# A change to a kernel

A Trainium2 kernel in raw Bass. Each change is traced through the code before it is run; then its result is given, and at the end why.

## The inputs

From the reference program:

~~~python
D_MODEL = 1024
BATCH = 1
SEQ = 2048
DEPTH = 2
DEC_BATCH = 8
DEC_SEQ = 8
PAST_LEN = 16384
PAGE_SIZE = 128
N_PAIRS = DEPTH // 2
GLA_HEADS = 4
GLA_DK = D_MODEL // 16
GLA_DV = D_MODEL // 8
GLA_RANK = 16
GLA_TAU = 16.0
RET_HEADS = 4
RET_DK = D_MODEL // 16
RET_DV = D_MODEL // 8
AB_CHUNK = 64
ROPE_BASE = 10000.0
GDN_HEADS = 8
GDN_DK = D_MODEL // 8
GDN_DV = D_MODEL // 8
CONV_W = 4
CONV_CH = GDN_HEADS * (2 * GDN_DK + GDN_DV)
GDN_CHUNK = 64
EPS = 1e-6
kernel_name = "hybrid_gla_retnet_gdn_adaln_step"
F32 = jnp.float32
_drawn_inputs = setup_inputs
def setup_inputs(seed: int = 0) -> dict:
    key = jax.random.key(seed)
    ks = jax.random.split(key, 24)
    nrm = jax.random.normal
    n_ab = 2 * GLA_HEADS * GLA_DK + 2 * GLA_HEADS * GLA_DV + GLA_RANK + 2 * RET_HEADS * RET_DK + 2 * RET_HEADS * RET_DV
    w_ab = GLA_HEADS * GLA_DV + RET_HEADS * RET_DV
    n_c = CONV_CH + GDN_HEADS * GDN_DV + 2 * GDN_HEADS
    w_c = GDN_HEADS * GDN_DV
    dt = jnp.exp(jax.random.uniform(ks[20], (N_PAIRS, GDN_HEADS), minval=np.log(1e-3), maxval=np.log(1e-1)))
    return {
        "x_prompt": nrm(ks[0], (BATCH, SEQ, D_MODEL), F32),
        "x_sample": nrm(ks[1], (DEC_BATCH, DEC_SEQ, D_MODEL), F32),
        "state_gla": 0.1 * nrm(ks[2], (N_PAIRS, DEC_BATCH, GLA_HEADS, GLA_DK, GLA_DV), F32),
        "state_ret": 0.1 * nrm(ks[3], (N_PAIRS, DEC_BATCH, RET_HEADS, RET_DK, RET_DV), F32),
        "state_delta": 0.1 * nrm(ks[4], (N_PAIRS, DEC_BATCH, GDN_HEADS, GDN_DK, GDN_DV), F32),
        "state_conv": nrm(ks[5], (N_PAIRS, DEC_BATCH, CONV_W - 1, CONV_CH), F32),
        "c_prompt": nrm(ks[6], (BATCH, D_MODEL), F32),
        "c_sample": nrm(ks[7], (DEC_BATCH, D_MODEL), F32),
        "w_ada": nrm(ks[8], (DEPTH, D_MODEL, 3 * D_MODEL), F32) * D_MODEL ** -0.5,
        "b_ada": 0.02 * nrm(ks[9], (DEPTH, 3 * D_MODEL), F32),
        "g_pre": 1.0 + 0.02 * nrm(ks[10], (DEPTH, D_MODEL), F32),
        "g_post": 1.0 + 0.02 * nrm(ks[11], (DEPTH, D_MODEL), F32),
        "w_in_ab": nrm(ks[12], (N_PAIRS, D_MODEL, n_ab), F32) * D_MODEL ** -0.5,
        "w_gla_gate_up": nrm(ks[13], (N_PAIRS, GLA_RANK, GLA_HEADS * GLA_DK), F32) * GLA_RANK ** -0.5,
        "b_gla_gate": 0.1 * nrm(ks[14], (N_PAIRS, GLA_HEADS * GLA_DK), F32),
        "g_norm_gla": 1.0 + 0.02 * nrm(ks[15], (N_PAIRS, GLA_DV), F32),
        "g_norm_ret": 1.0 + 0.02 * nrm(ks[16], (N_PAIRS, RET_DV), F32),
        "w_out_ab": nrm(ks[17], (N_PAIRS, w_ab, D_MODEL), F32) * w_ab ** -0.5,
        "w_in_c": nrm(ks[18], (N_PAIRS, D_MODEL, n_c), F32) * D_MODEL ** -0.5,
        "conv_c": nrm(ks[19], (N_PAIRS, CONV_W, CONV_CH), F32) * CONV_W ** -0.5,
        "a_log_c": jnp.log(jax.random.uniform(ks[21], (N_PAIRS, GDN_HEADS), minval=1.0, maxval=16.0)),
        "dt_bias_c": dt + jnp.log(-jnp.expm1(-dt)),
        "g_norm_c": 1.0 + 0.02 * nrm(ks[22], (N_PAIRS, GDN_DV), F32),
        "w_out_c": nrm(ks[23], (N_PAIRS, w_c, D_MODEL), F32) * w_c ** -0.5,
    }
def setup_inputs(seed=0):
    import zlib
    import numpy as np
    out = dict(_drawn_inputs(seed))
    spreads = {}
    factors = {'g_post': 3.959, 'g_norm_gla': 5.89, 'g_norm_ret': 5.768, 'g_norm_c': 7.105}
    for name, (base, spread) in spreads.items():
        noise = np.random.default_rng([zlib.crc32(name.encode()), seed]).standard_normal(out[name].shape)
        drawn = base * np.exp(spread * noise) if base else spread * noise
        out[name] = __import__('jax').numpy.asarray(drawn.astype(out[name].dtype))
    for name, factor in factors.items():
        out[name] = (out[name] * factor).astype(out[name].dtype)
    return out
~~~

## The kernel

This version passes the check below. Parts that the changes do not touch are left out, as marked.

~~~python
from contextlib import ExitStack
import numpy as np
import concourse.bass as bass
from concourse import mybir
F32 = mybir.dt.float32
BF16, F16 = mybir.dt.bfloat16, mybir.dt.float16
ALU = mybir.AluOpType
ACT = mybir.ActivationFunctionType
P = 128
D = 1024
KT = D // P
BLK = 512
TPB = BLK // P
NSEQ, LSEQ = 8, 8
NS = NSEQ * LSEQ
PAST = 16384
EPS = 1e-6
H = 8
DV = 128
DKA = 64
PAIRS = H // 2
TAU = 16.0
N_AB, N_C = 3088, 4112
CONV = 4
# ... lines 25 to 28 left out
def tables(seq):
# ... lines 30 to 35 left out
    same = (r // LSEQ == c // LSEQ) & (r < NS) & (c < NS)
# ... lines 37 to 52 left out
    head = np.stack([2 * g + i // DKA for g in range(2)], 1)
# ... lines 54 to 79 left out
class Phase:
# ... lines 81 to 83 left out
    def sb(self, name, shape, dt=F32):
        return self.stack.enter_context(self.nc.sbuf_tensor(f"{self.name}_{name}", shape, dt))
    def banks(self, names):
        return [self.stack.enter_context(self.nc.psum_tensor(f"{self.name}_{n}", [P, 512], F32)) for n in names]
# ... lines 88 to 97 left out
class Steps:
# ... lines 99 to 102 left out
    def link(self, ins, tick=None):
        ins.then_inc(self.sem, 1)
        self.k += 1
        self.eng.wait_ge(self.sem, self.base + self.k)
        if tick:
            self.eng.sem_inc(tick, 1)
    def close(self, per_turn):
        assert self.k == per_turn, (self.k, per_turn)
def wait(eng, sem, value):
    if not (isinstance(value, int) and value <= 0):
        eng.wait_ge(sem, value)
def wait_apart(eng, sem, value, tick):
    wait(eng, sem, value)
    eng.sem_inc(tick, 1)
def load_tables(eng, sem, dst, names, table_d):
    at = 0
    for n in names:
        c0, w = TABLE[n]
        eng.dma_start(dst[:, at:at + w], table_d[:, c0:c0 + w]).then_inc(sem, 16)
        at += w
def table_views(dst, names):
    at, out = 0, {}
# ... lines 125 to 134 left out
class Cond:
    RING, CH = 3, 6
# ... lines 137 to 139 left out
        self.ident, self.sel, self.sel_s = ident, sel, sel_s
# ... lines 141 to 143 left out
        self.small_in, self.mm, self.chain, self.mod_ready = s("c_small_in"), s("c_mm"), s("c_chain"), s("c_mod_ready")
# ... lines 145 to 149 left out
        src = self.io["w_ada"][self.layer].rearrange("(k p) n -> p k n", p=P)[:, :, n * 512:(n + 1) * 512]
# ... lines 151 to 158 left out
        before = [j for j in range(n) if self.psM[j] is self.psM[n]]
# ... lines 160 to 165 left out
    def add(self, dve, n):
        part, cols = self.mod[:, n * 512:(n + 1) * 512], slice((n % 2) * 512, (n % 2 + 1) * 512)
# ... lines 168 to 174 left out
        if n < 4:
            dve.scalar_tensor_tensor(part, part, 1.0, self.gpre[:, cols], ALU.add, ALU.mult).then_inc(self.mod_ready, 1)
        else:
            dve.tensor_tensor(part, part, self.gpost[:, cols], ALU.mult).then_inc(self.mod_ready, 1)
# ... lines 179 to 195 left out
    def gates(self, act):
        for j in range(4):
            act.wait_ge(self.spread, j + 1)
            dst, rows = (self.gp, P) if j < 2 else (self.gs, NS)
            act.activation(dst[:, (j % 2) * 512:(j % 2 + 1) * 512], self.psG[j][0:rows, :], ACT.Copy).then_inc(self.gate_ready, 1)
# ... lines 201 to 205 left out
class Prep:
    def __init__(self, nc, ph, layer, x_prompt, x_sample, modT, ident, nt, pst):
        self.nc, self.layer, self.xp, self.xs, self.modT, self.ident, self.nt = nc, layer, x_prompt, x_sample, modT, ident, nt
# ... lines 209 to 220 left out
        self.sq, self.msd, self.rsd, self.xnd, self.tr = s("square"), s("mean_square"), s("rstd"), s("normed"), s("x_turned")
# ... lines 222 to 225 left out
        src = self.xp[bass.ts(t, P), :] if n == P else self.xs
        sp.dma_start(self.x[par][0:n, :], src).then_inc(self.x_in[par], 16)
    def square(self, act, t, par, half, n, junk=None):
        act.wait_ge(self.x_in[par], 16 * (half + 1))
        if junk is None:
            wait(act, self.tr, t)
            junk = self.xn
        act.activation(junk[0:n, :], self.x[par][0:n, :], ACT.Square, accum_out=self.ss[0:n, par:par + 1]).then_inc(self.sq, 1)
    def first_square(self, act, t):
        self.square(act, t, t % 2, t // 2, P, self.room[:, 2 * t:2 * t + 2, :].rearrange("p k n -> p (k n)"))
    def rstd(self, pool, t, par, n):
        wait_apart(pool, self.sq, t + 1, self.tick)
# ... lines 238 to 240 left out
    def norm(self, dve, t, par, n):
        dve.wait_ge(self.rsd, t + 1)
        wait(dve, self.tr, t)
        dve.tensor_scalar(self.xn[0:n, :], self.x[par][0:n, :], self.rs[0:n, par:par + 1], None, ALU.mult).then_inc(self.xnd, 1)
    def turn(self, pe, t, n):
        pe.wait_ge(self.xnd, t + 1)
        wait(pe, self.hf_a, t)
        wait(pe, self.hf_v, t)
# ... lines 249 to 251 left out
    def raw_low(self, act, t):
        act.wait_ge(self.tr, t + 1)
        dst = self.room_next[:, 0:4, t * P:(t + 1) * P]
        act.activation(dst, self.pst[0][:].rearrange("p (k n) -> p k n", n=P), ACT.Copy).then_inc(self.hf_a, 1)
    def raw_high(self, dve, t):
        dve.wait_ge(self.tr, t + 1)
        dst = self.room_next[:, 4:8, t * P:(t + 1) * P]
        dve.tensor_copy(dst, self.pst[1][:].rearrange("p (k n) -> p k n", n=P)).then_inc(self.hf_v, 1)
    def first_low(self, act, modT_ready, m_a, m_v, hi):
# ... lines 261 to 267 left out
        def upper(k):
            act.wait_ge(m_v if k % 2 else m_a, k // 2 + 1)
            act.activation(self.h[0][:, k, :], raw[:, k, :], ACT.Copy).then_inc(hi, 1)
# ... lines 271 to 276 left out
        act.sem_inc(self.hi_done, TPB)
    def first_high(self, dve, modT_ready, m_v, hi, lo_p, lo_v):
# ... lines 279 to 293 left out
        dve.sem_inc(self.lo_done, TPB)
        dve.sem_inc(self.h_ready, 1)
# ... lines 296 to 299 left out
    def modulate_low(self, act, t):
        act.wait_ge(self.tr, t + 1)
        wait(act, self.lo_done, t)
# ... lines 303 to 307 left out
    def modulate_high(self, dve, t):
        dve.wait_ge(self.tr, t + 1)
        wait(dve, self.lo_done, t)
# ... lines 311 to 315 left out
    def modulate_sample(self, dve, chain, t):
        dve.wait_ge(self.tr, t + 1)
        wait(dve, self.lo_done, t)
        m = self.modT
        for k in range(KT):
            src = self.pst[k // 4][:, (k % 4) * P:(k % 4) * P + NS].rearrange("p (s l) -> p s l", l=LSEQ)
            dst = self.hf[:, k, 0:NS].rearrange("p (s l) -> p s l", l=LSEQ)
            last = dve.tensor_tensor(dst, src, bc(m[:, self.layer, 8 + k, 1:9].unsqueeze(2), [P, NSEQ, LSEQ]), ALU.mult)
        chain.link(last)
        for k in range(KT):
            dst = self.hf[:, k, 0:NS].rearrange("p (s l) -> p s l", l=LSEQ)
            last = dve.tensor_tensor(dst, dst, bc(m[:, self.layer, k, 1:9].unsqueeze(2), [P, NSEQ, LSEQ]), ALU.add)
        last.then_inc(self.hf_v, 1)
    def split_hi(self, act, t, low, col, n, copied):
        act.wait_ge(self.hf_a, low)
        act.wait_ge(self.hf_v, t + 1)
        wait(act, self.h_ready, copied)
        act.activation(self.hN[0][:, :, col:col + n], self.hf[:, :, 0:n], ACT.Copy).then_inc(self.hi_done, 1)
# ... lines 334 to 337 left out
    def copy(self, dve, tiles_done, pe_sem, pe_value, n):
        dve.wait_ge(self.lo_done, tiles_done)
        wait(dve, pe_sem, pe_value)
# ... lines 341 to 343 left out
class Weights:
    def __init__(self, nc, ph, src, units, slots, stage=None, place=None):
        self.src, self.units, self.slots = src.rearrange("(k p) n -> p k n", p=P), units, slots
# ... lines 347 to 352 left out
    def load(self, eng, u):
        if u < len(self.units):
            c0, m = self.units[u]
            wait(eng, self.lo_done, u - self.slots + 1)
            eng.dma_start(self.stage[u % self.slots][:, :, 0:m], self.src[:, :, c0:c0 + m]).then_inc(self.stage_in[u % self.slots], 16)
    def hi(self, act, u):
        self.load(act, u + self.slots - 1)
        if u < len(self.units):
            c0, m = self.units[u]
            act.wait_ge(self.stage_in[u % self.slots], 16 * (u // self.slots + 1))
            act.activation(self.place(0, c0, m), self.stage[u % self.slots][:, :, 0:m], ACT.Copy).then_inc(self.hi_done, 1)
# ... lines 364 to 379 left out
def phase_in_ab(nc, io, modT, seq):
    ph = Phase(nc, "inab")
    nb, nt = seq // BLK, seq // P
# ... lines 383 to 399 left out
    RING = 4
    bank = ph.banks([f"b{i}" for i in range(RING)])
# ... lines 402 to 447 left out
    def _(sp):
# ... lines 449 to 469 left out
        sp.sem_inc(u_free, 1)
        sp.sem_inc(r_free, 1)
        for n in range(4):
            sp.sem_inc(vz_out[n], 16)
        def outputs(b, n, tiles, next_loads):
# ... lines 475 to 490 left out
            sp.sem_inc(u_free, 1)
# ... lines 492 to 496 left out
            sp.sem_inc(r_free, 1)
            next_x(2)
            for j in range(4 * tiles):
# ... lines 500 to 502 left out
                dst = io["v0" if i < 2 else "z0"]
# ... lines 504 to 547 left out
    def _(act):
# ... lines 549 to 551 left out
        act.activation(cT[:], bank[3][:, 0:KT * C9].rearrange("p (k c) -> p k c", c=C9), ACT.Copy).then_inc(cT_ready, 1)
# ... lines 553 to 569 left out
        act.sem_inc(evac, RING)
        chain = Steps(act, act_chain)
        def groups(b, n, next_square, first=False):
# ... lines 573 to 575 left out
            for g in range(15 + 4 * ((n + P - 1) // P)):
                src = bank[g % RING]
                ready(g)
                if g == 0:
                    wait(act, centred, b)
                    wait(act, decays, b)
                    act.activation(glr[:, 0:n], src[0:16, 0:n], ACT.Copy).then_inc(evac, 1)
                elif g < 5:
                    if g == 1:
                        act.wait_ge(u_free, b + 1)
                    act.activation(u[:, g - 1, 0:n], src[:, 0:n], ACT.Copy).then_inc(evac, 1)
                elif g < 7:
                    act.activation(y[:, g - 5, 0:n], src[:, 0:n], ACT.Identity, bias=bgu[:, g - 5:g - 4]).then_inc(evac, 1)
                elif g < 11:
                    if g == 7:
                        act.wait_ge(r_free, b + 1)
                    act.activation(r[:, g - 7, 0:n], src[:, 0:n], ACT.Copy).then_inc(evac, 1)
                elif g < 15:
                    act.wait_ge(u_done, b + 1)
                    act.activation(rs[:, g - 11, 0:n], src[:, 0:n], ACT.Copy).then_inc(evac, 1)
                else:
# ... lines 597 to 599 left out
                    act.activation(vz[0:rows, j % 4, :], src[0:rows, :], ACT.Copy if i < 2 else ACT.Silu).then_inc(evac, 1)
# ... lines 601 to 605 left out
                if g == 9:
                    act.wait_ge(centred, b + 1)
                    wait(act, r_done, b)
# ... lines 609 to 649 left out
        chain = Steps(dve, dve_chain)
# ... lines 651 to 710 left out
    def _(pe):
        pe.wait_ge(first_in, 16 * len(first_names))
        pe.wait_ge(silu, 1)
        for k in range(KT):
            last = nc.tensor.transpose(bank[3][:, k * C9:(k + 1) * C9], c_silu[:, k * P:(k + 1) * P], tv["ident"][0:C9, 0:C9])
# ... lines 716 to 731 left out
        def groups(b, n, next_tiles):
            pe.wait_ge(prep.h_ready, b + 1)
            rows = min(n, P)
            for g in range(15 + 4 * ((n + P - 1) // P)):
                dst = bank[g % RING]
                before = g if g >= RING else RING - G + max(j for j in range(G) if j % RING == g)
                pe.wait_ge(evac, b * G + before + 1)
                if g < 5 or 7 <= g < 11:
# ... lines 740 to 742 left out
                    last = product(nc, dst[0:m, 0:n], lambda e, k: w_chan[e][:, k, at:at + m], lambda e, k: prep.h[e][:, k, 0:n])
                elif g < 7:
                    if g == 5:
                        pe.wait_ge(evac, RING + b * G + 1)
                    last = nc.tensor.matmul(dst[:, 0:n], wgu[:, (g - 5) * P:(g - 4) * P], glr[:, 0:n], start=True, stop=True)
                elif g < 15:
                    if g == 11:
                        pe.wait_ge(evac, RING + b * G + 11)
                    last = nc.tensor.matmul(dst[:, 0:n], tv["swap"], r[:, g - 11, 0:n], start=True, stop=True)
                else:
                    i, tc = divmod(g - 15, (n + P - 1) // P)
                    need(9 + 4 * i + 3)
                    last = product(nc, dst[0:rows, :], lambda e, k: prep.h[e][:, k, tc * P:tc * P + rows],
                                   lambda e, k: w_tok[e][:, i, k, :])
                last.then_inc(mm, 1)
                for tc, (t, r_) in enumerate(next_tiles):
# ... lines 759 to 765 left out
class Finish:
    def __init__(self, nc, ph, banks, w_src, stage, dst_p, dst_s):
# ... lines 768 to 780 left out
        self.yp, self.sq, self.ms1, self.ms2, self.rsd = s("projected"), s("y_square"), s("y_sum"), s("y_mean"), s("y_rstd")
# ... lines 782 to 784 left out
        src = src_p[bass.ts(t, P), :] if n == P else src_s
        sp.dma_start(self.x[par][0:n, :], src).then_inc(self.x_in[par], 16)
    def store(self, sp, t, par, n):
        sp.wait_ge(self.done, t + 1)
        dst = self.dst_p[bass.ts(t, P), :] if n == P else self.dst_s
        sp.dma_start(dst, self.x[par][0:n, :]).then_inc(self.out[par], 16)
    def project(self, pe, t, n, half, heads=range(H)):
        if 0 in heads:
            wait(pe, self.gated, t)
        for h in heads:
            for i, (a, b) in enumerate(PASSES):
# ... lines 796 to 800 left out
    def square(self, act, t, n, half):
        act.wait_ge(self.yp, 2 * t + half + 1)
        wait(act, self.ms1, t)
        act.activation(self.junk[0:n, half, :], self.banks[half][0:n, :], ACT.Square, accum_out=self.ss[0:n, half:half + 1]).then_inc(self.sq, 1)
    def rstd(self, pool, t, n):
        pool.wait_ge(self.sq, 2 * t + 2)
# ... lines 807 to 810 left out
        wait(pool, self.gated, t)
        pool.tensor_tensor(self.rs[0:n, :], self.ms[0:n, 1:2], self.mhalf[0:n, 0:1], ALU.pow).then_inc(self.rsd, 1)
    def gated_add(self, dve, t, par, half, n):
        dve.wait_ge(self.rsd, t + 1)
        wait(dve, self.done, t)
        dve.wait_ge(self.x_in[par], 16 * (half + 1))
        for i in range(2):
            c = slice(i * 512, (i + 1) * 512)
# ... lines 819 to 822 left out
def phase_mix_ab(nc, io, seq):
    ph = Phase(nc, "mixab")
    nt = seq // P
    names = ["ident", "incl", "incl_s", "seq", "sel", "sel_s"]
# ... lines 827 to 829 left out
    qk = [ph.sb(f"qk{i}", [P, 8, P]) for i in range(2)]
    v = [ph.sb(f"v{i}", [P, H, DV]) for i in range(2)]
    z = [ph.sb(f"z{i}", [P, H, DV]) for i in range(2)]
    dec = [ph.sb(f"dec{i}", [P, 8]) for i in range(2)]
    ktok = ph.sb("ktok", [P, PAIRS, P])
    sc = [ph.sb(f"sc{i}", [P, PAIRS, P]) for i in range(2)]
    S = ph.sb("S", [P, PAIRS, DV])
    S1 = ph.sb("S1", [P, PAIRS, DV])
    U = ph.sb("U", [P, PAIRS, DV])
    st = ph.sb("st", [P, H, 6])
    mv = ph.sb("mv", [P, H, 2])
    msq = ph.sb("msq", [P, H])
    mse = ph.sb("mse", [P, H])
# ... lines 843 to 853 stand in the diff
    dve_chain = s("dve_chain")
    sm_in, sm_out = s("sm_in"), s("sm_out")
# ... lines 856 to 863 stand in the diff
    mod = ph.sb("mod", [C9, 3 * D])
# ... lines 865 to 871 stand in the diff
    def state_rows(name, pair, sample):
        kind, h0 = (("gla", 2 * pair) if pair < 2 else ("ret", 2 * pair - 4))
        a = io[f"{name}_{kind}" if name == "state" else f"{kind}_{name}"]
        if sample:
            a = a if name == "state" else a[0]
            return a[:, h0:h0 + 2].rearrange("s h k v -> (h k) s v")
        return a[0, 0, h0:h0 + 2].rearrange("h k v -> (h k) v")
    def load_tile(sp, t, par, n):
        tok = bass.ts(t, P) if n == P else slice(seq, seq + NS)
        sp.dma_start(qk[par][:, :, 0:n], io["qk0"][:, :, tok].rearrange("g p n -> p g n")).then_inc(tile_in[par], 16)
        sp.dma_start(v[par][0:n], io["v0"][tok, :].rearrange("n (h d) -> n h d", h=H)).then_inc(tile_in[par], 16)
        sp.dma_start(z[par][0:n], io["z0"][tok, :].rearrange("n (h d) -> n h d", h=H)).then_inc(tile_in[par], 16)
        if n == P:
            sp.dma_start(dec[par][:], io["dec0"][:, bass.ds(t, 1), :].rearrange("p o c -> p (o c)")).then_inc(tile_in[par], 16)
        else:
            sp.dma_start(dec_s[:], io["dec0_s"]).then_inc(tile_in[par], 16)
    @block.sync
    def _(sp):
# ... lines 890 to 899 left out
        def turn(t, par, half, n, n2):
            if n2:
                sp.wait_ge(kv_done, t + 1)
                sp.wait_ge(on_ready, t + 1)
                sp.wait_ge(state_ready, t + 1)
# ... lines 905 to 912 left out
        for p in range(PAIRS):
            sp.dma_start(Ss[p][:], state_rows("state", p, True)).then_inc(sm_in, 16)
# ... lines 915 to 922 left out
        sp.wait_ge(state_ready, nt)
        for p in range(PAIRS):
            sp.dma_start(state_rows("prompt", p, False), S[:, p, :]).then_inc(sm_out, 16)
        sp.dma_start(fin.gate[0:NS, :], io["gate_s"][0]).then_inc(gate_in, 16)
        for p in range(PAIRS):
            sp.wait_ge(state_ready, nt + p + 1)
            sp.dma_start(state_rows("sample", p, True), Ss[p][:]).then_inc(sm_out, 16)
            if p == PAIRS - 2:
# ... lines 931 to 933 left out
        sp.wait_ge(fin.out[1], 16 * (nt // 2))
        sp.wait_ge(sm_out, 32 * PAIRS)
        sp.wait_ge(cond.out, 32)
    @block.gpsimd
    def _(pool):
# ... lines 939 to 944 stand in the diff
            wait_apart(pool, var_ready, t + 1, fin.tick)
            pool.tensor_scalar(mse[0:n, :], msq[0:n, :], EPS, None, ALU.add).then_inc(mean_eps, 1)
            pool.wait_ge(mean_eps, t + 1)
            wait(pool, on_ready, t)
            pool.tensor_tensor(rs[0:n, :], mse[0:n, :], fin.mhalf[0:n, :], ALU.pow).then_inc(rs_ready, 1)
# ... lines 950 to 963 left out
    def _(act):
        act.wait_ge(tile_in[0], 64)
        for unit in range(fin.weights.slots - 1):
            fin.weights.load(act, unit)
        def ktok_copy(t, n):
            act.wait_ge(turned, t + 1)
            wait(act, kv_done, t)
            act.activation(ktok[0:n], kv0[0:n, :].rearrange("p (g c) -> p g c", g=PAIRS), ACT.Copy).then_inc(ktok_ready, 1)
        def oT_copy(t, n):
            act.wait_ge(o_turned, t + 1)
            wait(act, fin.yp, 2 * t)
            for i in range(2):
                last = act.activation(fin.oT_hi[:, 4 * i:4 * i + 4, 0:n], turned_o(i, n), ACT.Copy, scale=gn[:, i:i + 1])
# ... lines 977 to 998 left out
            tile(t)
        fin.square(act, nt - 2, P, 1)
        oT_copy(nt - 1, P)
        cond.load(act, 3)
        fin.square(act, nt - 1, P, 0)
# ... lines 1004 to 1014 stand in the diff
        cond.gates(act)
        fin.square(act, nt, NS, 0)
        fin.square(act, nt, NS, 1)
    @block.vector
    def _(dve):
        dve.wait_ge(tab_in, 16 * len(names))
        dve.wait_ge(init, 1)
        chain = Steps(dve, dve_chain)
        def mask(t):
            dve.wait_ge(scored, t + 1)
            wait(dve, o_done, t)
            for e in range(2):
                b4 = sbank[e][:].rearrange("p (g c) -> p g c", g=PAIRS)
                for r0 in (0, DKA):
                    rows = slice(r0, r0 + DKA)
                    last = dve.tensor_tensor(sc[e][rows, :, r0:P], b4[rows, :, r0:P],
                                             bc(tv["incl"][rows, r0:P].unsqueeze(1), [DKA, PAIRS, P - r0]), ALU.mult)
            last.then_inc(masked, 1)
        def decay_in(t, par, half):
            dve.wait_ge(tile_in[par], 64 * (half + 1))
            wait(dve, state_ready, t)
            wait(dve, o_done, t)
            dve.tensor_tensor(S1[:], S[:], bc(dec[par][:, 0:4].unsqueeze(2), [P, PAIRS, DV]), ALU.mult).then_inc(s1_ready, 1)
        def head(src, h):
            return src[h % 2][:].rearrange("p (g c) -> p g c", g=PAIRS)[:, h // 2, :]
        def stats(t, n, src):
            for h in range(H):
                last = dve.bn_stats(st[0:n, h, :], src(h))
            chain.link(last, tick=fin.tick)
            for h in range(H):
                last = dve.bn_aggr(mv[0:n, h, :], st[0:n, h, :])
            chain.link(last)
            wait(dve, mean_eps, t)
            chain.link(dve.tensor_tensor(msq[0:n, 0:4], mv[0:n, 0:4, 0], mv[0:n, 0:4, 0], ALU.mult))
            dve.tensor_tensor(msq[0:n, 0:4], msq[0:n, 0:4], mv[0:n, 0:4, 1], ALU.add)
            dve.tensor_copy(msq[0:n, 4:8], mv[0:n, 4:8, 1]).then_inc(var_ready, 1)
        def norm_gate(t, par, n, src):
            dve.wait_ge(rs_ready, t + 1)
            wait(dve, o_turned, t)
            for h in range(4):
                dve.scalar_tensor_tensor(on[0:n, h, :], src(h), rs[0:n, h:h + 1], z[par][0:n, h, :], ALU.mult, ALU.mult)
            for h in range(4, H):
                last = dve.tensor_scalar(on[0:n, h, :], src(h), mv[0:n, h, 0:1], rs[0:n, h:h + 1], ALU.subtract, ALU.mult)
            chain.link(last)
# ... lines 1059 to 1070 stand in the diff
            for i in range(2):
                last = dve.scalar_tensor_tensor(fin.oT_lo[:, 4 * i:4 * i + 4, 0:n], turned_o(i, n), gn[:, i:i + 1],
                                                fin.oT_hi[:, 4 * i:4 * i + 4, 0:n], ALU.mult, ALU.subtract)
            last.then_inc(oT_ready, 1)
        def tile(t, par, half):
            early = t if isinstance(t, int) else 2
# ... lines 1077 to 1083 left out
            dve.wait_ge(o_done, t + 1)
            src = lambda h: head(obank, h)
# ... lines 1086 to 1097 left out
        fin.gated_add(dve, nt - 2, 0, nt // 2 - 1, P)
        oT_rest(nt - 1, P)
        dve.wait_ge(cond.small_in, 48)
        cond.add(dve, 0)
        fin.gated_add(dve, nt - 1, 1, nt // 2 - 1, P)
        def by_sequence(p):
# ... lines 1104 to 1109 stand in the diff
            b4 = sbank[e][0:NS, 0:PAIRS * NS].rearrange("p (g c) -> p g c", g=PAIRS)
            last = dve.tensor_tensor(sc[e][0:NS, :, 0:NS], b4, bc(tv["incl_s"][0:NS, 0:NS].unsqueeze(1), [NS, PAIRS, NS]), ALU.mult)
# ... lines 1112 to 1137 stand in the diff
                by_sequence(p + 2)
                cond.add(dve, 4 + p)
        dve.wait_ge(gate_in, 32)
        fin.gated_add(dve, nt, 0, nt // 2, NS)
    @block.tensor
    def _(pe):
        pe.wait_ge(tab_in, 16 * len(names))
# ... lines 1145 to 1151 stand in the diff
        def scores(t, par):
            wait_apart(pe, oT_ready, t - 1, fin.tick)
            for p in range(PAIRS):
                for e in range(2):
                    rows = slice(e * DKA, (e + 1) * DKA)
                    for j in (0, DKA):
                        last = nc.tensor.matmul(sbank[e][j:j + DKA, p * P + j:(p + 1) * P], qk[par][rows, 4 + p, j:j + DKA],
                                                qk[par][rows, p, j:P], start=True, stop=True)
            last.then_inc(scored, 1)
        def outputs(t, par):
            pe.wait_ge(masked, t + 1)
            pe.wait_ge(s1_ready, t + 1)
            wait(pe, on_ready, t)
            dst = lambda e, p: obank[e][:, p * P:(p + 1) * P]
            for p in range(PAIRS):
                for e in range(2):
                    nc.tensor.matmul(dst(e, p), sc[e][:, p, :], v[par][:, 2 * p + e, :], start=p == 0, stop=False)
            for p in range(PAIRS):
                for e in range(2):
                    rows = slice(e * DKA, (e + 1) * DKA)
                    last = nc.tensor.matmul(dst(e, p), qk[par][rows, p, :], S1[rows, p, :], start=False, stop=p == PAIRS - 1)
# ... lines 1173 to 1181 stand in the diff
            for h in range(H):
                last = nc.tensor.transpose(sbank[h // 4][:, (h % 4) * P:(h % 4) * P + n], on[0:n, h, :], ident[0:n, 0:n])
            last.then_inc(o_turned, 1)
        def tile(t, par, half):
            early = t if isinstance(t, int) else 2
# ... lines 1187 to 1208 left out
        pe.wait_ge(state_ready, nt)
# ... lines 1210 to 1212 left out
        fin.project(pe, nt - 1, P, 1)
        q, half = qk[0], nt // 2
        turn_k(nt, 0, half, NS)
        for p in range(PAIRS):
            for e in range(2):
# ... lines 1218 to 1239 stand in the diff
        pe.wait_ge(ktok_ready, nt + 1)
        turn_o(nt, NS)
        cond.chunk(pe, 3)
        pe.wait_ge(oT_ready, nt + 1)
# ... lines 1244 to 1252 stand in the diff
            if p == 2:
                cond.turn(pe)
                cond.spread_gates(pe)
        pe.wait_ge(cond.gate_ready, 4)
        fin.project(pe, nt, NS, 0)
        fin.project(pe, nt, NS, 1)
    ph.end()
def phase_in_c(nc, io, modT, seq):
    ph = Phase(nc, "inc")
    nb, nt = seq // BLK, seq // P
    names = ["ident", "incl", "incl_s"]
# ... lines 1264 to 1273 left out
    rows = so_room[:].rearrange("p i n -> p (i n)")
# ... lines 1275 to 1277 left out
    halo_s = ph.sb("halo_s", [P, NCH, NSEQ, CONV - 1])
# ... lines 1279 to 1283 left out
    RING = 4
    bank = ph.banks([f"b{i}" for i in range(RING)])
# ... lines 1286 to 1296 left out
    prep = Prep(nc, ph, 1, io["x1"], io["x1_s"], modT, tv["ident"], nt, pst)
# ... lines 1298 to 1310 left out
    def _(sp):
# ... lines 1312 to 1321 left out
        for i in range(2):
            sp.sem_inc(so_out[i], 16)
            sp.sem_inc(z_out[i], 16)
# ... lines 1325 to 1343 left out
        for i in range(3):
            sp.dma_start(rows_s[32 * i:32 * i + 3 * NSEQ, :],
# ... lines 1346 to 1351 left out
        sp.dma_start(io["conv_sample"][0].rearrange("s j c -> (s j) c"), tail_s[0:3 * NSEQ, :]).then_inc(tail_out, 16)
# ... lines 1353 to 1389 left out
    def _(act):
# ... lines 1391 to 1393 left out
        for i in range(3):
            last = act.activation(taps[:, 8 * i:8 * i + 8, :], thirds[i][:, 0:8 * CONV].rearrange("p (c i) -> p c i", i=CONV), ACT.Copy)
# ... lines 1396 to 1405 left out
        act.sem_inc(evac, RING)
        act.sem_inc(silu_done, 2)
        def groups(b, n, next_square, first=False):
# ... lines 1409 to 1412 left out
            for g in range(NCH + 3 * ((n + P - 1) // P)):
                src = bank[g % RING]
                act.wait_ge(mm, b * G + g + 1)
                if g < NCH:
                    act.wait_ge(conv_done, NCH * b + g + 1)
                    if n == BLK:
                        act.activation(ub[g % 2][:, CONV - 1:], src[:], ACT.Copy).then_inc(evac, 1)
                    else:
                        u3 = ub[g % 2][:, 0:NSEQ * 11].rearrange("p (s j) -> p s j", j=11)
                        act.activation(u3[:, :, CONV - 1:], src[:, 0:n].rearrange("p (s j) -> p s j", j=LSEQ), ACT.Copy).then_inc(evac, 1)
                else:
# ... lines 1424 to 1428 left out
                    else:
                        act.activation(ab[0:r, bass.ds(b * TPB + tc, 1), :].rearrange("p o c -> p (o c)"), src[0:r, 0:16], ACT.Copy).then_inc(evac, 1)
# ... lines 1431 to 1452 left out
        chain = Steps(act, act_chain)
# ... lines 1454 to 1457 left out
        chain.link(act.activation(tmp[1], tmp[1], ACT.Exp, scale=-1.0))
        chain.link(act.activation(tmp[1], tmp[1], ACT.Ln, bias=1.0))
        chain.close(4)
        act.sem_inc(b_exp, 1)
        for k in range(2):
            act.wait_ge(tail_turned, k + 1)
            for i in range(6):
                src = (bank + pst)[i]
                dst = (tail_p if k == 0 else tail_s)[0:(3 if k == 0 else 3 * NSEQ), i * 512:(i + 1) * 512]
                act.activation(dst, src[0:(3 if k == 0 else 3 * NSEQ), :], ACT.Copy).then_inc(tail_ready, 1)
# ... lines 1468 to 1470 left out
    def _(dve):
# ... lines 1472 to 1479 left out
        dve.sem_inc(conv_done, 2)
        chain = Steps(dve, dve_chain)
        LINKS = 5 * NCH
        def work(b, n, next_tiles):
            chain.turn(LINKS * b if n == BLK else LINKS * b + 1)
            for c in range(NCH):
                dve.wait_ge(evac, RING + b * G + c + 1)
                u_, a_ = ub[c % 2], acc[c % 2]
                if n == BLK:
                    win = lambda i: u_[:, i:i + BLK]
                    a_v, head, tail, h_ = a_[:], u_[:, 0:CONV - 1], u_[:, BLK:], halo[:, c, :]
                else:
# ... lines 1492 to 1494 left out
                    head, tail, h_ = u3[:, :, 0:CONV - 1], u3[:, :, LSEQ:], halo_s[:, c]
# ... lines 1496 to 1541 left out
    def _(pe):
        pe.wait_ge(tab_in, 16 * len(names))
        ident = tv["ident"]
# ... lines 1545 to 1558 left out
        def groups(b, n, next_tiles):
            pe.wait_ge(prep.h_ready, b + 1)
            for g in range(NCH + 3 * ((n + P - 1) // P)):
                dst = bank[g % RING]
# ... lines 1563 to 1608 left out
def phase_mix_c(nc, io, seq):
    ph = Phase(nc, "mixc")
    nt = seq // P
# ... lines 1612 to 1614 left out
    ident = tv["ident"]
# ... lines 1616 to 1621 left out
    ktok = [ph.sb(f"ktok{i}", [P, H, P]) for i in range(2)]
# ... lines 1623 to 1638 left out
    A0, A1, B0, B1, C0, C1, y0, y1 = ph.banks(["A0", "A1", "B0", "B1", "C0", "C1", "y0", "y1"])
# ... lines 1640 to 1646 left out
    Ss = ph.sb("Ss", [P, H, NSEQ, DV])
    s = ph.sem
    tab_in, gate_in, gn_in, oT_hi, init = s("tab_in"), s("gate_in"), s("gn_in"), s("oT_hi"), s("init")
    tile_in, rows_in, z_in = ([s(f"{n}{i}") for i in range(2)] for n in ("tile_in", "rows_in", "z_in"))
    k_turned, q_turned, v_turned, k_sq, q_sq = s("k_turned"), s("q_turned"), s("v_turned"), s("k_square"), s("q_square")
    ktok_ready, v_ready, k_eps, k_rs, k_rs2, wk_ready, ik_ready = (s(n) for n in (
# ... lines 1653 to 1660 left out
    r_mm, o1_mm, x_ready, o1_ready, v_mm, vn_ready, vd_ready, o2_mm, s_mm, o_ready, state_ready = (s(n) for n in (
        "r_mm", "o1_mm", "x_ready", "o1_ready", "v_mm", "vn_ready", "vd_ready", "o2_mm", "s_mm", "o_ready", "state_ready"))
    o_sq, so_ready, on_ready, o_turned, oT_ready, pool_chain = (s(n) for n in (
# ... lines 1664 to 1679 left out
    def nth(t, g, per=1, k=0):
# ... lines 1681 to 1688 left out
    def _(sp):
        def columns(t, n):
            return bass.ts(t, P) if n == P else slice(seq, seq + NS)
        def load_tile(t, par, n):
            sp.dma_start(qkv[par][:, :, 0:n], io["qkv1"][:, :, columns(t, n)].rearrange("c p n -> p c n")).then_inc(tile_in[par], 16)
            sp.dma_start(col[par][0:n, :], io["col1"][columns(t, n), :]).then_inc(tile_in[par], 16)
# ... lines 1695 to 1701 left out
        sp.wait_ge(tile_in[0], 32)
# ... lines 1703 to 1717 left out
        def next_z(t, par, n):
            sp.wait_ge(on_ready, nth(t - 1, 1))
# ... lines 1720 to 1726 left out
        for h in range(H):
            sp.dma_start(Ss[:, h], io["state_delta"][:, h].rearrange("s k v -> k s v")).then_inc(s_in, 16)
# ... lines 1729 to 1740 left out
        sp.wait_ge(state_ready, nth(nt - 1, 1))
# ... lines 1742 to 1745 left out
        for h in range(H):
            sp.wait_ge(state_ready, 2 * nt + h + 1)
            sp.dma_start(io["delta_sample"][0][:, h].rearrange("s k v -> k s v"), Ss[:, h]).then_inc(s_out, 16)
# ... lines 1749 to 1753 left out
    def _(pool):
# ... lines 1755 to 1757 left out
        pool.memset(S[:], 0.0).then_inc(init, 1)
        pool.wait_ge(fin.half_set, 2)
        pool.wait_ge(tab_in, 16 * len(names))
        chain = Steps(pool, pool_chain)
        def decay_logs(t, par, half, n, neg):
            pool.wait_ge(tile_in[par], 32 * (half + 1))
# ... lines 1764 to 1785 left out
        def decayed_values(t, par):
            for g in GRP:
                pool.wait_ge(vn_ready, nth(t, g))
                pool.tensor_tensor(vd[:, gs(g), :], vn[:, gs(g), :], bc(seg[par][:, gs(g), P - 1:P], [P, 4, DV]), ALU.mult).then_inc(vd_ready, 1)
# ... lines 1790 to 1799 left out
        def out_norms(t, n, base):
            chain.turn(base)
            for g in GRP:
# ... lines 1803 to 1810 left out
                pool.tensor_scalar(so[0:n, c], tq[3][0:n, c], DV ** -0.5, None, ALU.mult).then_inc(so_ready, 1)
# ... lines 1812 to 1816 left out
        def body(t, par, base, next_half, x_half, n2=P):
# ... lines 1818 to 1849 left out
    def _(act):
        act.dma_start(qkv[0][:], io["qkv1"][:, :, 0:P].rearrange("c p n -> p c n")).then_inc(tile_in[0], 16)
        act.dma_start(col[0][:], io["col1"][0:P, :]).then_inc(tile_in[0], 16)
        def weights_hi(units):
            for u in units:
                act.wait_ge(fin.weights.stage_in[u], 16)
                act.activation(fin.weights.w[0][:, :, u * P:(u + 1) * P], fin.weights.stage[u][:], ACT.Copy).then_inc(fin.weights.hi_done, 1)
        def last_decay(t, par, half, n):
            act.wait_ge(rows_in[par], 16 * (half + 1))
            if not isinstance(t, int) or t >= 2:
                act.wait_ge(state_ready, nth(t - 2, 1))
# ... lines 1861 to 1873 left out
        def key_copy(t, par, n, g):
            act.activation(ktok[par][0:n, gs(g), :], B[g][0:n], ACT.Copy).then_inc(ktok_ready, 1)
        def query_squares(t, n):
            wait(act, rq_eps, t)
# ... lines 1878 to 1888 left out
        def evacuate(t, k, g, halves, widths):
# ... lines 1890 to 1892 left out
            if not final or w == LEVELS[-1]:
                act.activation(blocks(T[HALF[0], gs(g), :], w, 0), blocks(LT[g][0][HALF[0]], w, 0), ACT.Copy).then_inc(t_lo, 1)
# ... lines 1895 to 1907 left out
        def across(t):
            act.wait_ge(y64_mm, t + 1)
            act.activation(Y64[HALF[1]], L64Y[HALF[1]], ACT.Copy, scale=-1.0).then_inc(y64_ready, 1)
# ... lines 1911 to 1929 left out
        def oT_copy(t, n):
            for g in GRP:
                act.wait_ge(o_turned, nth(t, g))
                act.activation(fin.oT_hi[:, gs(g), 0:n], yv[g][:, :, 0:n], ACT.Copy, scale=gn[:, 0:1]).then_inc(oT_hi, 1)
        def body(t, par, next_half, n2=P):
# ... lines 1935 to 1977 left out
        act.wait_ge(on_ready, nth(nt - 1, 1))
        for g in GRP:
            act.wait_ge(rt_mm, g + 1)
            act.activation(rt(g), A[g], ACT.Copy).then_inc(rt_ready, 1)
# ... lines 1982 to 1990 left out
    def _(dve):
        dve.wait_ge(tab_in, 16 * len(names))
        dve.wait_ge(init, 1)
# ... lines 1994 to 2071 left out
        def state(t, par):
            for g in GRP:
# ... lines 2074 to 2076 left out
                last.then_inc(state_ready, 1)
        def gate(t, par, half, n):
            dve.wait_ge(z_in[par], 16 * (half + 1))
            for g in GRP:
# ... lines 2081 to 2083 left out
                last.then_inc(on_ready, 1)
# ... lines 2085 to 2089 left out
        def gated(t, n, i):
            if i == 0:
                dve.wait_ge(fin.rsd, t + 1)
                wait(dve, fin.done, t)
# ... lines 2094 to 2097 left out
        def body(t, par, z_half, n2=P):
# ... lines 2099 to 2127 left out
        chain = Steps(dve, dve_chain)
# ... lines 2129 to 2144 left out
        dve.sem_inc(ekl_ready, 1)
        dve.wait_ge(s_in, 16 * H)
        def by_sequence(h):
            if h >= 2:
                dve.wait_ge(s_mm, 2 * nt + h - 1)
            dve.tensor_tensor(vdm[h % 2], bc(vd[0:NS, h:h + 1, :], [NS, NSEQ, DV]), bc(tv["seq"][0:NS, :].unsqueeze(2), [NS, NSEQ, DV]),
                              ALU.mult).then_inc(vdm_ready, 1)
# ... lines 2152 to 2155 left out
        for h in range(H):
# ... lines 2157 to 2163 left out
            last.then_inc(state_ready, 1)
# ... lines 2165 to 2171 left out
    def _(pe):
# ... lines 2173 to 2176 left out
        def turn_k(t, par, half, n, g):
            pe.wait_ge(tile_in[par], 32 * (half + 1))
# ... lines 2179 to 2184 left out
        def grams(t, par, n):
            for g in GRP:
                pe.wait_ge(ktok_ready, nth(t, g))
# ... lines 2188 to 2190 left out
        def turn_v(t, par, n):
            for g in GRP:
                wait(pe, o1_ready, nth(t - 1, g) if not isinstance(t, int) or t else 0)
# ... lines 2194 to 2208 left out
        def turn_o(t, n):
            wait(pe, fin.gated, t)
            for g in GRP:
                pe.wait_ge(on_ready, nth(t, g))
# ... lines 2213 to 2250 left out
        def levels(t, halves, widths, beside):
            if t:
                pe.wait_ge(o_ready, nth(t - 1, 1))
                pe.wait_ge(state_ready, nth(t - 1, 1))
# ... lines 2255 to 2311 left out
        def body(t):
# ... lines 2313 to 2329 left out
            if t >= 1:
                wait(pe, fin.weights.lo_done, UNITS)
# ... lines 2332 to 2344 left out
        pe.wait_ge(init, 1)
# ... lines 2346 to 2357 left out
        for g in GRP:
            for i, h in heads(g):
                dst = A[g][:, i, :].rearrange("p (e n) -> p e n", e=2)
# ... lines 2361 to 2383 left out
        for h in range(H):
            pe.wait_ge(vdm_ready, h + 1)
            if h >= 2:
                pe.wait_ge(state_ready, 2 * nt + h - 1)
# ... lines 2388 to 2393 left out
        for part in range(4):
# ... lines 2395 to 2437 left out
~~~

## The check

Each version is built for the chip and then run in the instruction-level simulator with its race detector on. The run must end, and the outputs must be finite and agree with the reference within bounds. A version can fail by a data race, a semaphore race, a deadlock, NaN or inf, wrong values, a read of memory that it has not written, or a refusal by the build. The simulator fills memory that was never written with NaN and refuses most reads of bytes that still belong to an earlier tile.

## Change 1, to the kernel above

~~~diff
--- before.py
+++ after.py
@@ -843,11 +843,11 @@
     rs = ph.sb("rs", [P, H])
     on = ph.sb("on", [P, H, DV])
     b_even, b_odd, o_even, o_odd, kv0, kv1, y0, y1 = ph.banks(["be", "bo", "oe", "oo", "kv0", "kv1", "y0", "y1"])
-    sbank, obank, kvbank = (b_even, b_odd), (o_even, o_odd), (kv0, kv1)
+    sbank, obank = (b_even, b_odd), (o_even, o_odd)
     s = ph.sem
     tab_in, gate_in, gn_in, oT_hi = s("tab_in"), s("gate_in"), s("gn_in"), s("oT_hi")
     tile_in = [s("tile_in0"), s("tile_in1")]
-    init, start = s("init"), s("start")
+    init, within = s("init"), s("within")
     turned, ktok_ready, scored, masked, s1_ready, o_done = s("k_turned"), s("ktok_ready"), s("scored"), s("masked"), s("s1_ready"), s("o_done")
     kv_done, state_ready = s("kv_done"), s("state_ready")
     var_ready, mean_eps, rs_ready, on_ready, o_turned, oT_ready = s("var_ready"), s("mean_eps"), s("rs_ready"), s("on_ready"), s("o_turned"), s("oT_ready")
@@ -856,8 +856,10 @@
     Ss = [ph.sb(f"Ss{i}", [P, NSEQ, DV]) for i in range(PAIRS)]
     fin = Finish(nc, ph, (y0, y1), io["w_out_ab"], Ss, io["x1"], io["x1_s"])
     dec_s = ph.sb("dec_s", [P, PAIRS, NSEQ])
-    vm = [ph.sb(f"vm{i}", [NS, NSEQ, 2 * DV]) for i in range(2)]
-    oi = ph.sb("oi", [P, H, NS])
+    vm_room = [ph.sb(f"vm{i}", [P, PAIRS * 9 * NS]) for i in range(2)]
+    vm = [a[0:NS, 0:NSEQ * 2 * DV].rearrange("n (s d) -> n s d", s=NSEQ) for a in vm_room]
+    qm = vm_room[1][:].rearrange("p (g c) -> p g c", g=PAIRS)
+    qm_diag = vm_room[1][:].rearrange("p (g s c) -> p g s c", g=PAIRS, s=NSEQ)[:, :, :, 0:LSEQ]
     cT = ph.sb("cT", [P, KT, C9])
     cT_in, vm_ready = s("cT_in"), s("vm_ready")
     ring = [ph.sb(f"cw{i}", [P, KT, 512]) for i in range(Cond.RING)]
@@ -865,7 +867,7 @@
     gpre, gpost = ph.sb("gpre", [C9, D]), ph.sb("gpost", [C9, D])
     cond = Cond(nc, ph, 1, io, io["modT"], [a[:] for a in ring], mod[:], gpre[:], gpost[:], qk[1][:].rearrange("p g n -> p (g n)"),
                 z[1][0:NS].rearrange("p h d -> p (h d)"), cT, tv["ident"], tv["sel"], tv["sel_s"],
-                (kv1, o_odd, y0, y1, y0, y1), o_even, (o_odd, y0, y1, o_even))
+                (kv1, kv1, y0, y1, y0, y1), o_even, (o_odd, y0, y1, o_even))
     block = ph.block()
     def turned_o(i, n):
         return sbank[i][:].rearrange("p (g c) -> p g c", g=4)[:, :, 0:n]
@@ -939,6 +941,7 @@
         pool.memset(fin.mhalf[:], -0.5).then_inc(fin.half_set, 1)
         pool.memset(sc[0][:], 0.0)
         pool.memset(sc[1][:], 0.0)
+        pool.memset(vm_room[1][:], 0.0)
         pool.memset(S[:], 0.0).then_inc(init, 1)
         pool.wait_ge(fin.half_set, 1)
         def rstd(t, n):
@@ -1004,11 +1007,6 @@
         fin.square(act, nt - 1, P, 1)
         ktok_copy(nt, NS)
         cond.load(act, 4)
-        act.wait_ge(o_done, nt + 1)
-        oi4 = oi[:].rearrange("p (g e) n -> p g e n", e=2)
-        for e in range(2):
-            last = act.activation(oi4[:, :, e, :], sbank[e][:, 0:PAIRS * NS].rearrange("p (g n) -> p g n", n=NS), ACT.Copy)
-        last.then_inc(start, 1)
         cond.load(act, 5)
         oT_copy(nt, NS)
         cond.take(act)
@@ -1059,12 +1057,7 @@
             dve.tensor_tensor(on[0:n, 4:H, :], on[0:n, 4:H, :], z[par][0:n, 4:H, :], ALU.mult).then_inc(on_ready, 1)
         def update(t, par):
             dve.wait_ge(kv_done, t + 1)
-            for e in range(2):
-                rows = slice(e * DKA, (e + 1) * DKA)
-                for i in range(2):
-                    kv = kvbank[i][:].rearrange("p (g e d) -> p g e d", g=2, e=2)[rows, :, e, :]
-                    last = dve.tensor_tensor(U[rows, 2 * i:2 * i + 2, :], S1[rows, 2 * i:2 * i + 2, :], kv, ALU.add)
-            chain.link(last)
+            chain.link(dve.tensor_tensor(U[:], S1[:], kv1[:].rearrange("p (g d) -> p g d", g=PAIRS), ALU.add))
             dve.tensor_tensor(S[:], U[:], bc(dec[par][:, 4:8].unsqueeze(2), [P, PAIRS, DV]), ALU.mult).then_inc(state_ready, 1)
         def oT_rest(t, n):
             dve.wait_ge(oT_hi, t + 1)
@@ -1104,6 +1097,8 @@
             dve.tensor_tensor(vm[p % 2][:], bc(v[0][0:NS, 2 * p:2 * p + 2, :].rearrange("n h d -> n (h d)").unsqueeze(1), [NS, NSEQ, 2 * DV]),
                               bc(tv["seq"][0:NS, :].unsqueeze(2), [NS, NSEQ, 2 * DV]), ALU.mult).then_inc(vm_ready, 1)
         chain.turn(5 * nt)
+        dve.wait_ge(tile_in[0], 64 * (nt // 2 + 1))
+        dve.tensor_copy(qm_diag, qk[0][:, 0:PAIRS, 0:NS].rearrange("p g (s l) -> p g s l", l=LSEQ))
         dve.wait_ge(scored, nt + 1)
         dve.wait_ge(o_done, nt)
         for e in range(2):
@@ -1112,26 +1107,20 @@
         last.then_inc(masked, 1)
         cond.add(dve, 1)
         by_sequence(0)
-        by_sequence(1)
-        dve.wait_ge(start, 1)
-        chain.link(dve.tensor_tensor(oi[:], oi[:], obank[0][:].rearrange("p (h n) -> p h n", n=NS), ALU.add))
-        dve.sem_inc(s1_ready, 1)
-        dve.wait_ge(o_done, nt + 2)
-        src = lambda h: obank[1 - h // 4][0:NS, (h % 4) * DV:(h % 4 + 1) * DV]
+        dve.wait_ge(o_done, nt + 1)
+        src = lambda h: head(obank, h)[0:NS]
         stats(nt, NS, src)
         norm_gate(nt, 0, NS, src)
         cond.add(dve, 2)
         oT_rest(nt, NS)
         cond.add(dve, 3)
+        by_sequence(1)
         dve.wait_ge(sm_in, 16 * PAIRS)
         for p in range(PAIRS):
             dve.wait_ge(kv_done, nt + p + 1)
-            sv = [kv0, kv1, b_even, b_odd]
-            for i in range(4):
-                for e in range(2):
-                    rows = slice(e * DKA, (e + 1) * DKA)
-                    kv = sv[i][:].rearrange("p (s e d) -> p s e d", s=2, e=2)[rows, :, e, :]
-                    last = dve.tensor_tensor(Ss[p][rows, 2 * i:2 * i + 2, :], Ss[p][rows, 2 * i:2 * i + 2, :], kv, ALU.add)
+            for i, kv in enumerate((kv0, kv1)):
+                part = Ss[p][:, 4 * i:4 * i + 4, :]
+                last = dve.tensor_tensor(part, part, kv[:].rearrange("p (s d) -> p s d", s=4), ALU.add)
             chain.link(last)
             dve.tensor_tensor(Ss[p][:], Ss[p][:], bc(dec_s[:, p, :].unsqueeze(2), [P, NSEQ, DV]), ALU.mult).then_inc(state_ready, 1)
             if p < 2:
@@ -1145,7 +1134,7 @@
         ident = tv["ident"]
         def turn_k(t, par, half, n):
             pe.wait_ge(tile_in[par], 64 * (half + 1))
-            wait(pe, state_ready, t)
+            wait(pe, ktok_ready, t)
             for p in range(PAIRS):
                 last = nc.tensor.transpose(kv0[0:n, p * P:(p + 1) * P], qk[par][:, 4 + p, 0:n], ident)
             last.then_inc(turned, 1)
@@ -1173,9 +1162,11 @@
             last.then_inc(o_done, 1)
         def key_values(t, par):
             pe.wait_ge(ktok_ready, t + 1)
+            wait(pe, state_ready, t)
             for p in range(PAIRS):
-                last = nc.tensor.matmul(kvbank[p // 2][:, (p % 2) * 256:(p % 2 + 1) * 256], ktok[:, p, :],
-                                        v[par][:, 2 * p:2 * p + 2, :], start=True, stop=True)
+                for e in range(2):
+                    rows = slice(e * DKA, (e + 1) * DKA)
+                    last = nc.tensor.matmul(kv1[rows, p * DV:(p + 1) * DV], ktok[:, p, rows], v[par][:, 2 * p + e, :], start=True, stop=True)
             last.then_inc(kv_done, 1)
         def turn_o(t, n):
             pe.wait_ge(on_ready, t + 1)
@@ -1218,22 +1209,22 @@
                 rows = slice(e * DKA, (e + 1) * DKA)
                 last = nc.tensor.matmul(sbank[e][0:NS, p * NS:(p + 1) * NS], q[rows, 4 + p, 0:NS], q[rows, p, 0:NS], start=True, stop=True)
         last.then_inc(scored, 1)
-        pe.wait_ge(on_ready, nt)
         cond.chunk(pe, 1)
         pe.wait_ge(masked, nt + 1)
         pe.wait_ge(sm_in, 16 * PAIRS)
+        pe.wait_ge(on_ready, nt)
+        dst = lambda e, p: obank[e][0:NS, p * P:(p + 1) * P]
         for p in range(PAIRS):
             for e in range(2):
-                rows = slice(e * DKA, (e + 1) * DKA)
-                nc.tensor.matmul(obank[0][:, (2 * p + e) * NS:(2 * p + e + 1) * NS], v[0][0:NS, 2 * p + e, :], sc[e][0:NS, p, 0:NS],
-                                 start=True, stop=True)
-                for sq in range(NSEQ):
-                    last = nc.tensor.matmul(sbank[e][:, p * NS + sq * LSEQ:p * NS + (sq + 1) * LSEQ], Ss[p][rows, sq, :],
-                                            q[rows, p, sq * LSEQ:(sq + 1) * LSEQ], start=True, stop=True)
-        last.then_inc(o_done, 1)
-        pe.wait_ge(s1_ready, nt + 1)
-        for h in (4, 5, 6, 7, 0, 1, 2, 3):
-            last = nc.tensor.transpose(obank[1 - h // 4][0:NS, (h % 4) * DV:(h % 4 + 1) * DV], oi[:, h, :], ident)
+                last = nc.tensor.matmul(dst(e, p), sc[e][0:NS, p, 0:NS], v[0][0:NS, 2 * p + e, :], start=p == 0, stop=False)
+        last.then_inc(within, 1)
+        pe.wait_ge(within, 1)
+        for sq in range(NSEQ):
+            for p in range(PAIRS):
+                for e in range(2):
+                    rows = slice(e * DKA, (e + 1) * DKA)
+                    last = nc.tensor.matmul(dst(e, p), qm[rows, p, sq * NS:(sq + 1) * NS], Ss[p][rows, sq, :],
+                                            start=False, stop=sq == NSEQ - 1 and p == PAIRS - 1)
         last.then_inc(o_done, 1)
         pe.wait_ge(fin.gated, nt)
         cond.chunk(pe, 2)
@@ -1244,9 +1235,10 @@
         for p in range(PAIRS):
             pe.wait_ge(vm_ready, p + 1)
             pe.wait_ge(state_ready, nt + p)
-            sv = [kv0, kv1, b_even, b_odd]
-            for i in range(4):
-                last = nc.tensor.matmul(sv[i][:], ktok[0:NS, p, :], vm[p % 2][:, 2 * i:2 * i + 2, :], start=True, stop=True)
+            for i, kv in enumerate((kv0, kv1)):
+                for e in range(2):
+                    rows = slice(e * DKA, (e + 1) * DKA)
+                    last = nc.tensor.matmul(kv[rows, :], ktok[0:NS, p, rows], vm[p % 2][:, 4 * i:4 * i + 4, e * DV:(e + 1) * DV], start=True, stop=True)
             last.then_inc(kv_done, 1)
             if p < 2:
                 cond.chunk(pe, 4 + p)
~~~

### Trace

1. Hunks, all in `phase_mix_ab` (nt = 16, NS = 64, PAIRS = 4).
- 843: `kvbank` goes; semaphore `start` becomes `within`.
- 856: `oi` goes; `vm_room[i]` is [128, 2304] fp32; `vm`, `qm` and `qm_diag` are views of it.
- 865: the `psM` banks of Cond change `o_odd` to `kv1` for chunk 1.
- 939: Pool memset of `vm_room[1]`.
- 1004: the ACT copy into `oi` and its `o_done` wait go.
- 1059: `update` reads only `kv1`, in one add.
- 1104: a new DVE copy from `qk[0]` into `qm_diag`.
- 1112: `by_sequence(1)` moves later; stats read `obank` after `o_done >= nt+1`; the state add reads `kv0` and `kv1`.
- 1145: `turn_k` waits on `ktok_ready` in place of `state_ready`.
- 1173: `key_values` waits on `state_ready` and writes `kv1` in halves of 64 partitions.
- 1218: sample outputs accumulate in `obank`, with a `within` wait.
- 1244: sample key-value products go to `kv0` and `kv1`.

2. Views. `qm` rows are 576 wide. `qm_diag` has s = 8 and c = 72, so element (g, s, l) sits at g·576 + 72s + l. In `qm[.., p, sq*64:(sq+1)*64]` that is local column 72sq + l − 64sq = 8sq + l, which is the token's own column. For sq = 7 the columns are 504..511, inside 448..511. Block sq−1 ends at 64sq − 1, below 72sq, so it holds no foreign data. The zeros come from the memset. `vm` uses 2048 of 2304 columns. SBUF grows by 2 × 1024 bytes and loses the 2048 bytes of `oi`, so the net change is zero.

3. Is the memset ordered before its users? It carries no increment. The next Pool instruction, the memset of `S`, increments `init`. The Trainium skill, GPSIMD Engine Reference, says that core k serves its own 16 partitions and starts the next instruction once its share of the current one is finished. Both memsets span all 128 partitions, so `init` follows every core's share. DVE has `dve.wait_ge(init, 1)` at its top, ahead of the copy. PE reaches `qm` only after `masked >= 17`, which comes from DVE.

4. Is the copy into `qm_diag` ordered?
- Its source is covered by `tile_in[0] >= 64·9 = 576`, the same count `turn_k(nt, 0, 8, NS)` uses.
- It has no increment of its own. The mask `tensor_tensor` after it carries `masked`, on a queue that the PSUM page of the Trainium skill calls strict FIFO for VectorE, and PE waits on `masked >= 17` before reading `qm`.
- The mask ops read `sbank` and `tv`, not `vm_room[1]`, so no same-engine read-after-write arises.
- `by_sequence(1)` overwrites `vm_room[1]`. It comes after `o_done >= 17`, which the last `qm` matmul increments, and after several chain links. The overwrite is therefore behind both the PE reads and the copy.

5. Prompt `key_values`. `ktok[:, p, rows]` is [128, 64], and the output `kv1[rows, p*128:(p+1)*128]` starts at partition 0 or 64, which are legal column tiles. Each matmul is its own start/stop group, so clearing bits destroys no data. The row (e, k) and column (p, d) layout matches `U` and `S1`.
- Rewrite of `kv1`: for t = 1 the wait is `state_ready >= 1`, and for t = 15 it is `>= 15`. That increment follows the chained add that read `kv1`.
- Rewrite of `kv0`: `turn_k(t)` waits on `ktok_ready >= t`, the ACT copy of tile t−1, which is now the only prompt reader of `kv0`.
- Could a cycle form? `state_ready` t needs `kv_done` t from the earlier `key_values`. The `tile` bodies are left out, and the old kernel waited for the same value earlier in PE order, in `turn_k`.

6. Cond chunks on `kv1`. Chunk 0 follows `pe.wait_ge(state_ready, nt)`. Chunk 1 now shares `kv1` with chunk 0. The line `before = [j for j in range(n) if self.psM[j] is self.psM[n]]` gives [0] for n = 1; the wait built from it is left out. DVE runs `cond.add(dve, 0)` before its `scored >= 17` wait, so the add does not depend on anything after chunk 1. The removed `on_ready >= nt` wait guarded `o_odd`, and it reappears ahead of the `obank` writes. `cond.add(dve, 1)` precedes `by_sequence(0)`, whose `vm_ready` gates the p = 0 write to `kv1`.

7. Accumulation in `obank[e]`. The first group has `start=p == 0`. It clears the bits for quadrants 0–1 of each bank, and p = 1..3 then overwrite disjoint columns whose bits are clear. All 512 columns are then set, and the 64 `qm` matmuls add onto them. The result for token n is its within-sequence part plus q·Ss of its own sequence, since the other sequences meet zero columns. The old code formed the same sum, also with undecayed `Ss`.
- Do different row tiles collide in a bank? The first group uses rows 0–63 for both banks. The second uses rows 64–127 for `o_odd`. `last.then_inc(within, 1)` followed by `pe.wait_ge(within, 1)` separates the two groups. Within the second group each bank sees only one row range.
- `head(obank, h)` selects bank h%2 and block h//2, which matches `dst(e, p)` with h = 2p + e.

8. Counts. `o_done` now ends at 17, and DVE waits for 17. The mask's `o_done >= 16` wait is unchanged. The `s1_ready` increment and its wait at 17 are removed together. `within` has one increment and one wait.

9. Waits lost with the ACT block. `cond.load(act, 5)` no longer follows `o_done >= 17`. It refills ring slot 2, and the guard inside `load` is left out. Chunk 2 was issued after the `o_done` 17 increment in the old code too, so that wait never guarded the slot. `oT_copy(nt)` waits on `o_turned` itself.
- `turn_o(nt)` writes `sbank`. Its last reader is now the DVE mask, which precedes `on_ready` 17.

10. Sample state. For p = 0 PE waits on `vm_ready >= 1` and `state_ready >= 16`; `ktok_ready >= 17` earlier frees `kv0`. The operand `vm[..][:, 4i:4i+4, e*128:(e+1)*128]` has 512 columns and fills one bank on 64 partitions. For p = 1 the waits are `vm_ready >= 2`, which DVE gives before waiting on `kv_done` 17, and `state_ready >= 17`, after the adds that read both banks. `by_sequence(2)` and `by_sequence(3)` follow `kv_done` 17 and 18, which free `vm[0]` and `vm[1]`. The DVE writes to `Ss[p]` come after `o_done >= 17`, so PE's reads of `Ss` are over. `cond.turn` and `spread_gates` touch `obank` after p = 2's `state_ready >= 18`, well after `norm_gate(nt)`.

11. Weighing. No printed line shows an unordered access, a count mismatch or a cycle. The riskiest new access is PE's read of `qm`, whose writer has no increment of its own; `pe.wait_ge(masked, nt + 1)` closes it through DVE queue order. The next risk is chunk 1 on `kv1`, whose guard is built from `before` in lines left out. The forecast is a pass.

Verdict before the run: it passes the check (chance of passing: 77 in 100).

### Result

The version passed the check. It also gave the right result on a Trainium2 chip.

## Why change 1 passed

A near version failed with a data race:

~~~text
PsumBankConflict: PSUM bank conflict (core 0): PE WRITE(mixab_oo) and the earlier PE WRITE(mixab_oo) both use PSUM bank 3, partitions 0-31, and nothing orders them: the earlier instruction is PE instruction #4590 and engine PE is only synchronized with PE instructions through #4574. PSUM collision: two Tensor Engine matmuls from different row tiles (stationary operands at SBUF partitions 0 and 64, tiling mode 64x64) write the same PSUM bank quadrant (partitions 0-63 and 0-63) without ordering. The PE array runs different row tiles of one tiling mode concurrently; on trn2 this is NRT error 1004 (PSUM_COLLISION) at 4 or more fp32 columns per matmul and silently wrong sums at 1-2 columns.
[cut]
~~~

From that version to this one:

~~~diff
--- before.py
+++ after.py
@@ -848,5 +848,5 @@
     tab_in, gate_in, gn_in, oT_hi = s("tab_in"), s("gate_in"), s("gn_in"), s("oT_hi")
     tile_in = [s("tile_in0"), s("tile_in1")]
-    init = s("init")
+    init, within = s("init"), s("within")
     turned, ktok_ready, scored, masked, s1_ready, o_done = s("k_turned"), s("ktok_ready"), s("scored"), s("masked"), s("s1_ready"), s("o_done")
     kv_done, state_ready = s("kv_done"), s("state_ready")
@@ -1217,5 +1217,7 @@
         for p in range(PAIRS):
             for e in range(2):
-                nc.tensor.matmul(dst(e, p), sc[e][0:NS, p, 0:NS], v[0][0:NS, 2 * p + e, :], start=p == 0, stop=False)
+                last = nc.tensor.matmul(dst(e, p), sc[e][0:NS, p, 0:NS], v[0][0:NS, 2 * p + e, :], start=p == 0, stop=False)
+        last.then_inc(within, 1)
+        pe.wait_ge(within, 1)
         for sq in range(NSEQ):
             for p in range(PAIRS):
~~~

The weakest place was the new sample accumulation into `obank`. The first group, `matmul(dst(e, p), sc[e][0:NS, p, 0:NS], ...)`, has its stationary operand at SBUF partitions 0–63 for both banks. The second group uses `qm[rows, p, ...]` with `rows = slice(e * DKA, (e + 1) * DKA)`, so for e = 1 it starts at partition 64 and writes `o_odd` on the same output partitions 0–63.

The deciding rule is in the Trainium skill, PSUM — Partial Sum Buffer: matmuls of different row tiles must not use one bank at the same time, and software has to separate them. The message agrees and names the pair: two PE writes to `mixab_oo`, stationary operands at partitions 0 and 64, tiling mode 64x64. They are likely the last e = 1 matmul of the first group and the first e = 1 matmul on `qm`.

The near version has the same two loops with nothing between them. This version adds `last.then_inc(within, 1)` and `pe.wait_ge(within, 1)`. That page also states that matmuls complete in program order, so the increment on the last of the 8 covers them all. `o_even` needs no such wait: both groups use partitions 0–63. Within the second group each bank sees one row range only.

The trace in hindsight. Step 7 decided it: it asked whether row tiles collide in `o_odd` and closed the question with the `within` pair, the lines the near version lacks.

One count in step 7 is loose: "the 64 `qm` matmuls add onto them" in `obank[e]`; 64 is the total, 32 per bank.

Steps 5, 6 and 9 rested on left-out lines: the `tile` bodies, the wait built from `before`, and the guard in `cond.load`. The pass settles these for the run checked: no cycle, no race on `kv1` or on the ring. It also settles step 4's copy into `qm_diag`, ordered through `masked` without an increment of its own.

To carry over. When a change makes several matmul groups accumulate into one PSUM bank, list the start partition of each stationary operand per bank. Where 64-row tiles at partitions 0 and 64, in one tiling mode, write the same bank and output partitions, look for a semaphore wait on PE that covers the earlier matmul, or an explicit drain, between them.
